# A change to a kernel

A Trainium2 kernel in raw Bass. Each change is traced through the code before it is run; then its result is given, and at the end why.

## The inputs

From the reference program:

~~~python
D_MODEL = 1024
BATCH = 1
SEQ = 1024
DEPTH = 2
N_META = 16
CONV_WIDTH = 4
NORM_EPS = 1e-6
RG_WIDTH = 2 * D_MODEL
RG_BLOCK = 256
RG_BLOCKS = RG_WIDTH // RG_BLOCK
RG_C = 8.0
DN_HEAD_DIM = 128
DN_QK_HEADS = D_MODEL // DN_HEAD_DIM
DN_V_HEADS = 2 * DN_QK_HEADS
DN_QK_WIDTH = DN_QK_HEADS * DN_HEAD_DIM
DN_V_WIDTH = DN_V_HEADS * DN_HEAD_DIM
DN_CONV_CH = 2 * DN_QK_WIDTH + DN_V_WIDTH
DN_PROJ = DN_CONV_CH + DN_V_WIDTH + 4 * DN_V_HEADS
CHUNK = 64
N_A_LAYERS = (DEPTH + 1) // 2
N_B_LAYERS = DEPTH // 2
kernel_name = "hybrid_rglru_gdn_meta_encoder"
_drawn_inputs = setup_inputs
def setup_inputs(seed: int = 0) -> dict:
    key = jax.random.key(seed)
    ks = jax.random.split(key, 16)
    nrm = jax.random.normal
    f32 = jnp.float32
    a0 = jax.random.uniform(ks[8], (N_A_LAYERS, 2, RG_WIDTH), f32, 0.9, 0.999)
    dt = jax.random.uniform(ks[13], (N_B_LAYERS, 2, DN_V_HEADS), f32, 0.001, 0.1)
    return {
        "x": nrm(ks[0], (BATCH, SEQ, D_MODEL), f32),
        "meta_tokens": nrm(ks[1], (N_META, D_MODEL), f32),
        "norm_w": 1.0 + 0.1 * nrm(ks[2], (DEPTH, 2, D_MODEL), f32),
        "rg_w_in": nrm(ks[3], (N_A_LAYERS, D_MODEL, 2 * RG_WIDTH), f32) * D_MODEL ** -0.5,
        "rg_conv_w": nrm(ks[4], (N_A_LAYERS, CONV_WIDTH, RG_WIDTH), f32) * CONV_WIDTH ** -0.5,
        "rg_conv_b": 0.01 * nrm(ks[5], (N_A_LAYERS, RG_WIDTH), f32),
        "rg_gate_w": nrm(ks[6], (N_A_LAYERS, 2, 2, RG_BLOCKS, RG_BLOCK, RG_BLOCK), f32) * RG_BLOCK ** -0.5,
        "rg_gate_b": 0.1 * nrm(ks[7], (N_A_LAYERS, 2, 2, RG_BLOCKS, RG_BLOCK), f32),
        "rg_lambda": jnp.log(a0) - jnp.log1p(-a0),
        "rg_w_out": nrm(ks[9], (N_A_LAYERS, RG_WIDTH, D_MODEL), f32) * RG_WIDTH ** -0.5,
        "dn_w_in": nrm(ks[10], (N_B_LAYERS, D_MODEL, DN_PROJ), f32) * D_MODEL ** -0.5,
        "dn_conv_w": nrm(ks[11], (N_B_LAYERS, CONV_WIDTH, DN_CONV_CH), f32) * CONV_WIDTH ** -0.5,
        "dn_a_log": jnp.log(jax.random.uniform(ks[12], (N_B_LAYERS, 2, DN_V_HEADS), f32, 1.0, 16.0)),
        "dn_dt_bias": jnp.log(jnp.expm1(dt)),
        "dn_norm_w": 1.0 + 0.1 * nrm(ks[14], (N_B_LAYERS, DN_HEAD_DIM), f32),
        "dn_w_out": nrm(ks[15], (N_B_LAYERS, DN_V_WIDTH, D_MODEL), f32) * DN_V_WIDTH ** -0.5,
    }
def setup_inputs(seed=0):
    import zlib
    import numpy as np
    out = dict(_drawn_inputs(seed))
    spreads = {}
    factors = {}
    for name, (base, spread) in spreads.items():
        noise = np.random.default_rng([zlib.crc32(name.encode()), seed]).standard_normal(out[name].shape)
        drawn = base * np.exp(spread * noise) if base else spread * noise
        out[name] = __import__('jax').numpy.asarray(drawn.astype(out[name].dtype))
    for name, factor in factors.items():
        out[name] = (out[name] * factor).astype(out[name].dtype)
    return out
~~~

## The kernel

This version passes the check below. Parts that the changes do not touch are left out, as marked.

~~~python
import math
from contextlib import ExitStack
import numpy as np
import concourse.bass as bass
from concourse import mybir
F32 = mybir.dt.float32
F32R = mybir.dt.float32r
ALU = mybir.AluOpType
ACT = mybir.ActivationFunctionType
P = 128
D = 1024
KT = D // P
SEQ, META = 1024, 16
T = SEQ + META
CH = 104
NC = T // CH
# ... lines 17 to 20 left out
W = 2048
WT = W // P
RG_BLOCKS = 8
QK_HEADS = 8
V_HEADS = 16
EPS = 1e-6
LEVELS = 7
# ... lines 28 to 36 left out
    def semaphore(self, name):
        self.sems.append(self.enter_context(self.nc.semaphore(name)))
        return self.sems[-1]
# ... lines 40 to 42 left out
            self._passed.append(self.semaphore("passed"))
        return self._passed[0]
    def counter(self, name, per=0, start=1, ahead=0, given=0):
        self.counters.append(Sem(self.semaphore(name), per, start, ahead, given))
        return self.counters[-1]
    def block(self):
        if self.counters:
            with self.nc.Block() as block:
                def begin(e, which):
                    for k in self.counters[which::5]:
                        e.sem_inc(k.sem, k.start + k.given)
                block.gpsimd(lambda e: begin(e, 0))
                block.vector(lambda e: begin(e, 1))
                block.scalar(lambda e: begin(e, 2))
                block.tensor(lambda e: begin(e, 3))
                block.sync(lambda e: begin(e, 4))
        return self.programs.enter_context(self.nc.Block())
# ... lines 60 to 64 left out
                def _(e):
                    numbers = sorted(sem.num for sem in self.sems)
                    while numbers:
                        k = 1
                        while k < len(numbers) and numbers[k] == numbers[0] + k:
                            k += 1
                        e.sem_clear(range(numbers[0], numbers[0] + k))
                        numbers = numbers[k:]
        return super().__exit__(*exc)
class Sem:
    def __init__(self, sem, per=0, start=1, ahead=0, given=0):
        self.sem, self.per, self.start, self.ahead, self.given = sem, per, start, ahead, given
    def at(self, n, k):
        return n * self.per + (self.start + self.ahead + k)
def build(nc, x, meta_tokens, norm_w, rg_w_in, rg_conv_w, rg_conv_b, rg_gate_w, rg_gate_b, rg_lambda,
          rg_w_out, dn_w_in, dn_conv_w, dn_a_log, dn_dt_bias, dn_norm_w, dn_w_out, out):
    with ExitStack() as top:
        def sb(stack, name, shape, dt=F32, **side):
            return stack.enter_context(nc.sbuf_tensor(name, shape, dt, **side))
# ... lines 84 to 87 left out
        h_dram = nc.dram_tensor("h_scratch", (KT, P, T), F32, kind="Internal").ap()
        o_dram = nc.dram_tensor("o_scratch", (WT, P, T), F32, kind="Internal").ap()
        rows_dram = nc.dram_tensor("rows_scratch", (2, 2 * V_HEADS, T), F32, kind="Internal").ap()
        nq_dram = nc.dram_tensor("nq_scratch", (QK_HEADS, NC, CH, 8 * CH), F32, kind="Internal").ap()
        qk_dram = nc.dram_tensor("qk_scratch", (2 * QK_HEADS, P, T), F32, kind="Internal").ap()
        z_dram = nc.dram_tensor("z_scratch", (V_HEADS, P, T), F32, kind="Internal").ap()
        krow_dram = nc.dram_tensor("krow_scratch", (QK_HEADS, CH, NC * P), F32, kind="Internal").ap()
        vrow_dram = nc.dram_tensor("vrow_scratch", (QK_HEADS, CH, NC * 2 * P), F32, kind="Internal").ap()
        ps = top.enter_context(nc.psum_tensor("ps", [P, 8, 512], F32))
# ... lines 97 to 100 left out
            "after": sb(top, "after", [CH, 2, CH]),
# ... lines 102 to 113 left out
        y, ysum = (sb(s3, "rgo_y", [P, KT, T], side="right")[:, :, :], sb(s3, "rgo_ysum", [P, T], side="right")[:, :])
        with ExitStack() as s:
# ... lines 116 to 118 left out
            with ExitStack() as s2:
# ... lines 120 to 122 left out
                norms(nc, sb, ps, c, "n0", h_dram, None, None, 0, 0, yhi, ylo, h=h,
                      first=(room, [rg_w_in[0].rearrange("(k p) m -> p k m", p=P)[:, :, j * P:(j + 1) * P]
# ... lines 125 to 130 stand in the diff
                 for i, name in enumerate(("gc", "beta", "eg", "tail", "gt"))}
            t["pair"] = sb(s2, "pair", [CH, 2, NC, 16])
            t["swap"] = c["upto"][:, 1, :]
            t["alone"] = sb(s2, "alone", [CH, 2])
            with ExitStack() as s:
# ... lines 136 to 138 left out
                with s3:
                    with ExitStack() as s4:
                        ab = {"raw": sb(s4, "ab_raw", [P, KT, 4 * V_HEADS]),
                              "hi": sb(s4, "ab_hi", [P, KT, 4 * V_HEADS], F32R),
                              "lo": sb(s4, "ab_lo", [P, KT, 4 * V_HEADS], F32R),
                              "w": cols[:, :, 3 * W:3 * W + 4 * V_HEADS]}
                        norms(nc, sb, ps, c, "n1", h_dram, y, ysum, 1, 2, yhi, ylo, ab=ab,
# ... lines 146 to 156 stand in the diff
        prow = sb(s, "prow", [P, 3, P])
        ROWS = 4
# ... lines 159 to 161 left out
        sem = lambda n: s.semaphore(n)
# ... lines 163 to 167 left out
        block = s.block()
        @block.sync
        def _(e):
# ... lines 171 to 265 left out
        def _(e):
            for k in range(NC):
                if k == 1:
                    e.wait_ge(act_done, 3)
                    n = softplus(e, work, tmp[:, 1, :], tmp[:, 2, :], lambda i: work[:, i, :], dve_done)
                    e.tensor_scalar(c["rg_half_c"][:, :], work[:, 3, :], -4.0, None, ALU.mult)
                    e.tensor_scalar(c["rg_neg_half_c"][:, :], work[:, 3, :], 4.0, None, ALU.mult) \
                        .then_inc(dve_done, 1)
                    e.wait_ge(dve_done, n + 1)
                e.wait_ge(row_t, k + 1)
                src = ps[:, 2 * (k % 2):2 * (k % 2) + 2, 0:4 * CH].rearrange("p a (b t) -> p a b t", t=CH)
                dst = ht[:, :, k * CH:(k + 1) * CH].rearrange("p (a b) t -> p a b t", b=4)
                e.tensor_copy(dst, src).then_inc(row_free, 1)
# ... lines 279 to 324 left out
def norms(nc, sb, ps, c, tag, h_dram, yt, ysum, post, pre, yhi, ylo, out=None, h=None, ab=None, first=None,
          lead=None):
    par = c["par"]
    with Phase(nc) as s:
        ht = sb(s, tag + "_h", [P, KT, T]) if h is None else h
        sq = sb(s, tag + "_sq", [P, 2, T])
        RN, TMP = (1, 3) if lead else (2, 4)
        rn = sb(s, tag + "_rn", [P, RN, T])
# ... lines 333 to 336 left out
        sem = lambda n: s.semaphore(tag + n)
        h_in = [sem(f"h_in{k}") for k in range(KT)]
        squared, summed, ln_done, rn_done = sem("squared"), sem("summed"), sem("ln"), sem("rn")
        added, scaled, stored, hi_done, lo_done = (sem(x) for x in ("added", "scaled", "stored", "hi", "lo"))
# ... lines 341 to 345 left out
        block = s.block()
# ... lines 347 to 474 left out
        def _(e):
            if ab:
                e.wait_ge(ab_in, 16)
                e.tensor_copy(ab["hi"][:, :, :], ab["raw"][:, :, :]).then_inc(ab_hi, 1)
                e.wait_ge(ab_hi, 1)
                e.tensor_tensor(ab["lo"][:, :, :], ab["raw"][:, :, :], ab["hi"][:, :, :], ALU.subtract) \
                    .then_inc(ab_lo, 1)
            for j in range(2) if first or lead else ():
                raw, hi, lo = (first or lead)[0]
                e.wait_ge(w_in[j], 16)
                e.tensor_copy(hi[:, j, :], raw[:, j, :]).then_inc(w_hi, 1)
                e.wait_ge(w_hi, j + 1)
                e.tensor_tensor(lo[:, j, :], raw[:, j, :], hi[:, j, :], ALU.subtract).then_inc(w_lo, 1)
def hold(e, passed):
    e.sem_inc(passed, 1)
# ... lines 490 to 493 left out
    def __init__(self, nc, sb, s, tag, parts, act_units=0, ahead=0, room=None, come=0, given=None):
        per = len(parts)
        self.passed = s.passed
        self.parts = parts
        self.raw, self.hi, self.lo = room or weight_room(sb, s, tag)
# ... lines 499 to 501 left out
        self.hi_done = s.counter(tag + "_w_hi", per - act_units, 1, ahead, given)
        self.split = s.counter(tag + "_w_split", per, 2, ahead, given)
    def load(self, e, n, j, *pairs, gone=0):
        e.wait_ge(self.split.sem, self.split.at(n, j - 1 - gone))
        hold(e, self.passed)
        for view, src in pairs:
            e.dma_start(view(self.raw[:, j % 2, :]), src).then_inc(self.loaded[j % 2].sem, 16)
# ... lines 509 to 513 left out
    def split_unit(self, e, n, j, tile, used, hi_by_act=None, nth=None, gone=0):
        slot = j % 2
        self.wait_unit(e, n, j, tile, used, gone)
        if hi_by_act:
            e.wait_ge(hi_by_act.sem, hi_by_act.at(n, nth + 1))
        else:
            before = 2 if j >= 4 and self.hi_done.per < len(self.parts) else 0
            hold(e, self.passed)
            e.tensor_copy(self.hi[:, slot, :], self.raw[:, slot, :]).then_inc(self.hi_done.sem, 1)
            e.wait_ge(self.hi_done.sem, self.hi_done.at(n, j + 1 - before - gone))
        e.tensor_tensor(self.lo[:, slot, :], self.raw[:, slot, :], self.hi[:, slot, :], ALU.subtract) \
            .then_inc(self.split.sem, 1)
# ... lines 526 to 528 left out
def project(e, ps, bank, wt, blocks, moving, first=True, last=True):
    end = len(blocks) - 1
    for k, ((slot, col), (mhi, mlo)) in enumerate(zip(blocks, moving)):
        whi, wlo = wt.hi[:, slot, col:col + P], wt.lo[:, slot, col:col + P]
        for i, (t0, tn) in enumerate(EVEN):
            o = ps[:, bank + i, 0:tn]
            e.matmul(o, whi, mhi[:, t0:t0 + tn], start=(first and k == 0), stop=False)
            e.matmul(o, whi, mlo[:, t0:t0 + tn], start=False, stop=False)
            ins = e.matmul(o, wlo, mhi[:, t0:t0 + tn], start=False, stop=(last and k == end))
    return ins
# ... lines 539 to 541 left out
def even_parts(ps, bank, row):
    yield ps[:, bank + 1:bank + 3, 0:346], row[:, 348:T].rearrange("p (a t) -> p a t", a=2)
    yield ps[:, bank, 0:348], row[:, 0:348]
def conv_taps(e, acc, xpad, weight, sem, n, base, these=(1, 2, 3)):
# ... lines 546 to 549 left out
def rg_loop(nc, sb, ps, c, yhi, ylo, room, w_in, gate_w, o_dram, w_out, y, ysum, twin, o_raw):
    with Phase(nc) as s:
        wt = Weights(nc, sb, s, "rg", (1, 1, 2, 2, 1, 1), 2, ahead=2, room=room, come=1)
        (xpad, o1), (xc, o2), (zs, o15) = twin(s, "xpad", [P, 2, T + 4]), twin(s, "xc", [P, 2, T]), twin(s, "zs", [P, 2, T])
# ... lines 554 to 556 left out
        asq = sb(s, "asq", [P, T])
        first_raw, o0 = twin(s, "o_first", [P, 2, T])
        both = lambda m: (m[:, 0, 0:T], m[:, 1, 0:T])
        o_rows = [both(o0), both(o1), both(o2), both(xhi), both(xlo), *zip(yhi, ylo), both(o13[:, 1]),
                  both(o13[:, 0]), both(o15)]
        o_src = [m[:, 1, 0:T] for m in (first_raw, xpad, xc, xhi_raw, xlo_raw)] + o_raw + [v[:, 1, 1], a[:, 0, 0], a[:, 0, 1]]
        xpar, gpar, dpar = sb(s, "xpar", [P, 2, 2]), sb(s, "gpar", [P, 2, 8]), sb(s, "dpar", [P, 3, 2])
        S = lambda name, per=0, start=1: s.counter("rg_" + name, per, start)
# ... lines 565 to 574 left out
        o_out = [S("o_out0", 16, 16), S("o_out1", 16, 16)]
        wo = Weights(nc, sb, s, "rgo", (1, 1, 1, 1), room=room, given=0)
        o_in = [s.semaphore(f"rgo_o_in{k}") for k in range(WT - 2)]
        hi_done, lo_dve, lo_pool = (s.semaphore("rgo_" + name) for name in ("ohi", "olo_dve", "olo_pool"))
        step, y_out = s.counter("rgo_step", 4, 2), s.counter("rgo_y_out", 4, 3)
        zeroed, half, squared, summed = (s.counter("rgo_" + name, per) for name, per in
                                         (("zeroed", 0), ("half", 1), ("squared", 2), ("summed", 2)))
        block = s.block()
        par = c["par"]
        LAST = RG_BLOCKS - 1
        OPU = 4
# ... lines 586 to 592 left out
            def store(n):
                for t in range(2):
                    e.wait_ge(odone.sem, odone.at(n, t - 1))
                    hold(e, s.passed)
                    e.dma_start(o_dram.rearrange("a p t -> p a t")[:, bass.ds(n * 2 - 2 + t, 1), :],
                                a[:, 0, t:t + 1, :]).then_inc(o_out[t].sem, 16)
# ... lines 599 to 601 left out
            def turn(n, first, last):
                gone = 2 if last else 0
                if not last:
                    columns(n, X0, n * 256 + 256), columns(n, X1, n * 256 + 256 + P)
                for i, d in enumerate((1, 0)):
                    src = gate_w[0, d].rearrange("g n (t p) m -> p g (n t) m", p=P)
                    wt.load(e, n, G0 + i, *[
                        (lambda r, g=g: r.rearrange("p (g t m) -> p g t m", g=2, t=2)[:, g],
                         src[:, g, bass.ds(n * 2, 2), :]) for g in range(2)], gone=gone)
                if not first:
                    store(n)
                columns(n, Z0, n * 256 + W, gone), columns(n, Z1, n * 256 + W + P, gone)
            out_cols = w_out[0].rearrange("(u k p) m -> p u k m", p=P, k=OPU)
            def out_columns(n, j):
                wo.load(e, n, j, (lambda r: r.rearrange("p (k m) -> p k m", k=OPU),
                                  out_cols[:, j, :, bass.ds(n * 2 * P, 2 * P)]))
            def load(*ks):
                for k in ks:
                    e.dma_start(o_src[k], o_dram[k]).then_inc(o_in[k], 16)
# ... lines 621 to 677 left out
            def out_low(k):
                e.wait_ge(hi_done, k + 1)
                e.tensor_tensor(o_rows[k][1], o_src[k], o_rows[k][0], ALU.subtract).then_inc(lo_pool, 1)
# ... lines 681 to 726 left out
            def out_product(j, i, t):
                k = OPU * j + i
                return project(e, ps, 3 * t, wo, [(j % 2, i * 2 * P + t * P)], [o_rows[k]], k == 0, k == WT - 1)
            def row_ready(k):
                if k in BY_POOL:
                    e.wait_ge(lo_pool, BY_POOL.index(k) + 1)
                else:
                    e.wait_ge(lo_dve, BY_DVE.index(k) + 1)
# ... lines 735 to 795 left out
            def out_high(k):
                if k < WT - 2:
                    e.wait_ge(o_in[k], 16)
                else:
                    e.wait_ge(odone.sem, odone.at(LAST, 2))
                e.activation(o_rows[k][0], o_src[k], ACT.Copy).then_inc(hi_done, 1)
# ... lines 802 to 885 left out
        def _(e):
# ... lines 887 to 946 left out
            def out_low(k):
                e.wait_ge(hi_done, k + 1)
                e.tensor_tensor(o_rows[k][1], o_src[k], o_rows[k][0], ALU.subtract).then_inc(lo_dve, 1)
# ... lines 950 to 954 left out
            for k in range(11, WT):
                out_low(k)
            e.memset(ysum, 0.0).then_inc(zeroed.sem, 1)
            e.wait_ge(zeroed.sem, zeroed.at(0, 1))
            with e.Fori(0, KT // 2) as n:
                for t in range(2):
# ... lines 961 to 1055 stand in the diff
    with Phase(nc) as s:
        wt = Weights(nc, sb, s, "dn", (1,) * 6, room=room, come=2)
        qk, vo, zs = (sb(s, name, [P, 2, T]) for name in ("p_qk", "p_vo", "p_zs"))
        vrow, krow = sb(s, "p_vrow", [CH, NC, 2, P])[:, :, :, :], sb(s, "p_krow", [CH, NC, P])
        xpad, tht = sb(s, "p_xpad", [P, 2, T + 4]), sb(s, "p_tht", [P, 2, T])
        sq, rn = sb(s, "p_sq", [P, 2, T]), sb(s, "p_rn", [P, 2, T])
        dpar = sb(s, "p_dpar", [P, 4, 4])
        RING = 5
# ... lines 1064 to 1068 left out
        nq = [nq_rn[:, 0], nq_rn[:, 1]] + [nq_own[:, i] for i in range(RING - 2)]
        raw = sq[0:CH].rearrange("p a t -> p (a t)").rearrange("p (k q i) -> p k q i", k=NC, q=2)
        near, next_to = tht[0:CH, 0, :].rearrange("p (k i) -> p k i", k=NC), c["upto"][:, 0, 80:80 + NC]
        part = lambda v, at, n: v[:, at:at + n]
# ... lines 1073 to 1083 left out
        sem = lambda n: s.semaphore("ab_" + n)
        consts_in, rows_out, ab_t, act, dve = (sem(n) for n in ("consts_in", "rows_out", "ab_t", "act", "dve"))
        sp, gdone, swap_done, swapped, g_exp = (sem(n) for n in ("sp", "g", "swap_done", "swapped", "g_exp"))
        sums_done, tabs, row_t, row_out, stored = (sem(n) for n in ("sums", "tabs", "row_t", "row_out", "stored"))
        turned_d = lambda v, dd: v[:, slice(None) if dd == 0 else slice(None, None, -1),
                                   dd * V_HEADS:(dd + 1) * V_HEADS]
        S = lambda name, per=0, start=1: s.counter("dp_" + name, per, start)
# ... lines 1091 to 1104 left out
        block = s.block()
# ... lines 1106 to 1115 left out
            def load(n, j):
                wt.load(e, n, j, (lambda r: r.rearrange("p (k m) -> p k m", k=KT),
                                  cols[:, :, bass.ds(n * MUL[j] + OFF[j], P)]))
# ... lines 1119 to 1491 left out
        def _(e):
# ... lines 1493 to 1496 left out
                e.tensor_copy(bcol[:, :, :, :], t["beta"][:, :, :, bass.ds(n * 2, 2)]).then_inc(cols_done.sem, 1)
# ... lines 1498 to 1528 left out
                    e.tensor_copy(t["beta"][:, dd, :, :], turned_d(btok, dd)).then_inc(dve, 1)
# ... lines 1530 to 1534 left out
                    e.scalar_tensor_tensor(t["pair"][:, dd], src, paired[:, dd:dd + 1], t["pair"][:, dd],
                                           ALU.mult, ALU.mult).then_inc(dve, 1)
# ... lines 1537 to 1628 left out
                systems(8, 9)
                pairs()
# ... lines 1631 to 1637 stand in the diff
    SLOTS = LEVELS + 2
    YS, ZS = LEVELS + 1, LEVELS + 1
    PIECES_AT = {0: (0, 0), 2: (0, 1), 3: (0, 2), 4: (0, 3), 5: (1, 0), 6: (1, 1), 7: (1, 2), 8: (1, 3)}
# ... lines 1641 to 1659 stand in the diff
        qk_in, krow_in, vrow_in, z_in = ([S(f"{name}_in{i}", 16, 16) for i in (0, 1)]
                                         for name in ("qk", "krow", "vrow", "z"))
        c_in = [S(f"c_in{i}", 16 * STEPS, 16) for i in (0, 1)]
        nq_in, nt_done = [S(f"nq_in{i}", 64, 16) for i in range(NC)], each("nt", 2)
        ym, yev, zm, zev = each("ym", YS), each("yev", YS), each("zm", ZS), each("zev", LEVELS)
        u_done, tb_done, twos_done = each("u"), each("tb"), each("twos")
        qd_done, kt_done, vm, vn_done, om, oacc = (each(x) for x in ("qd", "kt", "vm", "vn", "om", "oacc"))
        ksm, r_done, sm, snew = (S(x, 2 * (NC - 1)) for x in ("ksm", "r", "sm", "snew"))
# ... lines 1668 to 1673 stand in the diff
        cs = lambda g, d: slice(chunk(g, d) * CH, (chunk(g, d) + 1) * CH)
        D4 = lambda v: v.rearrange("p (d r) i -> p d r i", d=2)
        par_of = lambda g: g // NC % 2
        def nth(g, i, k):
            return g // 2 * 2 * k + 2 * i + g % 2 + 1
        def inner(g, first):
            return g // NC * (NC - 1) + g % NC + (0 if first else 1)
        def late(g):
            return g // NC * PAIRS + g % NC - PAIRS + 1
# ... lines 1683 to 1689 stand in the diff
                    if lo <= g < hi:
                        inverse(g, l + 1)
                for g in (2 * p + 2, 2 * p + 3):
                    if lo <= g < hi:
                        pre(g, l)
                if l in PIECES_AT:
                    g = 2 * p - 2 + PIECES_AT[l][0]
                    if lo <= g < hi:
                        state(g, PIECES_AT[l][1])
                g = {6: 2 * p - 2, 1: 2 * p - 3}.get(l)
                if g is not None and lo <= g < hi and g % NC >= PAIRS:
# ... lines 1701 to 1719 stand in the diff
            rows = rows_dram[0].rearrange("(d h) t -> d h t", d=2)
            def load(n, h):
                i = h % 2
                if h >= 2:
                    e.wait_ge(om.sem, om.at(n, (h - 2) * NC + NC))
                    e.wait_ge(kt_done.sem, kt_done.at(n, (h - 2) * NC + NC))
                    e.wait_ge(gated.sem, gated.at(n, (h - 2) * 5 + 5))
# ... lines 1727 to 1737 left out
            def store(n, h):
                e.wait_ge(gated.sem, gated.at(n, 5 * h + 5))
                hold(e, s.passed)
                e.dma_start(o_dram.rearrange("a p t -> p a t")[:, bass.ds(n * 4 + 2 * h, 2), :], vo[:, h]) \
                    .then_inc(o_out[h].sem, 16)
            def load_systems(n, g):
                if g >= NC:
                    e.wait_ge(om.sem, om.at(n, g - NC + 1))
                hold(e, s.passed)
                for d in range(2):
                    src = nq_dram.rearrange("n k c (d x) -> c n k d x", d=2)
                    e.dma_start(nq[:, g % NC, d].rearrange("c q r i -> c (q r i)").unsqueeze(1),
                                src[:, bass.ds(n * 2 + g // NC, 1), chunk(g, d), d, :]).then_inc(nq_in[g % NC].sem, 16)
            def decay_rows(n, g):
                b = g % 2
                if g >= 2:
                    e.wait_ge(om.sem, om.at(n, g - 1))
                hold(e, s.passed)
                for d in range(2):
# ... lines 1757 to 1776 stand in the diff
            load(0, 0)
            for g in range(2, NC):
                load_systems(0, g)
            for g in range(6):
                decay_rows(0, g)
                if g == 1:
# ... lines 1783 to 1791 stand in the diff
            for b in range(2):
                e.tensor_copy(twos[:, b, 0:m4].rearrange("p (m i) -> p m i", m=4), eye).then_inc(eye_done.sem, 1)
            def make(n):
                def pre(g, l):
# ... lines 1796 to 1800 left out
                    if g >= 4:
                        e.wait_ge(zm.sem, zm.at(n, nth(g - 4, 0, ZS)))
                    e.tensor_tensor(D4(nhr[:, g % 4, :, :]), v, eyes, ALU.add).then_inc(nt_done.sem, 1)
                    e.wait_ge(nt_done.sem, nt_done.at(n, 2 * g + 1))
                    e.tensor_tensor(v, v, eyes, ALU.subtract).then_inc(nt_done.sem, 1)
                def inverse(g, l):
# ... lines 1807 to 1814 left out
                def state(g, piece):
# ... lines 1816 to 1834 left out
                    ins.then_inc(kt_done.sem, 1)
                def final(h, l):
                    if l - SLOTS not in GATE_AT:
                        return
                    q = GATE_AT.index(l - SLOTS)
                    v = slice(2 * q * CH, (2 * q + 2) * CH)
                    e.wait_ge(scaled.sem, scaled.at(n, 5 * h + q + 1))
# ... lines 1842 to 1848 stand in the diff
            MS = (3, 2, 1, 0)
# ... lines 1850 to 1854 left out
            def make(n):
                def inverse(g, l):
# ... lines 1857 to 1893 left out
                def state(g, piece):
# ... lines 1895 to 1929 left out
                    else:
# ... lines 1931 to 1939 left out
                        ins.then_inc(om.sem, 1)
                def finish(g):
                    e.wait_ge(sq_done.sem, sq_done.at(n, late(g)))
                    e.wait_ge(sum_out.sem, sum_out.at(n, late(g) - 2))
# ... lines 1944 to 1950 stand in the diff
                def inverse(g, l):
                    if not 1 <= l <= LEVELS:
                        return
                    b = g % 2
                    e.wait_ge(zm.sem, zm.at(n, nth(g, l - 1, ZS)))
                    if l == 1 and g >= 2:
                        e.wait_ge(u_done.sem, u_done.at(n, g - 1))
                    e.activation(zz[:, b, :, :], ps[0:CH, 2 * b + 1, 0:m4], ACT.Copy).then_inc(zev.sem, 1)
                def state(g, piece):
# ... lines 1960 to 1978 left out
                def finish(g):
# ... lines 1980 to 1982 left out
                    e.activation(both(g, rn.rearrange("p r (k i) -> p k r i", i=CH)), ps[:, 4 + late(g) % 2, 0:m4].rearrange("p (a r i) -> p a r i", a=2, r=2),
                                 ACT.Copy).then_inc(sum_out.sem, 1)
                def final(h, l):
                    for at, func, done, kw in ((LN_AT, ACT.Ln, ln_done, dict(scale=1.0 / P, bias=c["eps"][:, 0:1])),
                                               ([SLOTS + x for x in EXP_AT], ACT.Exp, rn_done, dict(scale=-0.5))):
                        if l in at:
                            q = at.index(l)
                            if func == ACT.Ln and q == 0:
                                e.wait_ge(sum_out.sem, sum_out.at(n, PAIRS * (h + 1)))
                            elif func == ACT.Exp:
                                e.wait_ge(ln_done.sem, ln_done.at(n, 5 * h + q + 1))
# ... lines 1994 to 2000 stand in the diff
                i = h % 2
                if h:
                    e.wait_ge(vn_done.sem, vn_done.at(n, (h - 2) * NC + NC))
                    e.wait_ge(kt_done.sem, kt_done.at(n, (h - 2) * NC + NC))
                for d in range(2):
                    e.tensor_scalar(head["pair"][:, i, d], tabs["pair"][:, d, :, bass.ds(n * 4 + 2 * h, 2)],
                                    tabs["alone"][:, d:d + 1], None, ALU.add).then_inc(heads.sem, 1)
# ... lines 2008 to 2014 left out
            def make(n):
                def pre(g, l):
# ... lines 2017 to 2052 left out
                def state(g, piece):
# ... lines 2054 to 2076 left out
                    elif piece == 3 and k >= PAIRS:
                        e.wait_ge(om.sem, om.at(n, g + 1))
                        src = ps[:, 6, 0:m4].rearrange("p (d r i) -> p d r i", d=2, r=2)
                        dst = both(g, vo[:, i].rearrange("p r (k i) -> p k r i", i=CH))
                        e.wait_ge(oacc.sem, oacc.at(n, g))
                        e.tensor_tensor(dst, dst, src, ALU.add).then_inc(oacc.sem, 1)
                def final(h, l):
                    if l - SLOTS not in SCALE_AT:
                        return
                    q = SCALE_AT.index(l - SLOTS)
                    e.wait_ge(rn_done.sem, rn_done.at(n, 5 * h + q + 1))
                    v = slice(2 * q * CH, (2 * q + 2) * CH)
                    t = vo[:, h, :, v]
# ... lines 2090 to 2096 stand in the diff
def kernel(**inputs):
    import concourse.bacc as bacc
# ... lines 2099 to 2109 left out
~~~

## The check

Each version is built for the chip and then run in the instruction-level simulator with its race detector on. The run must end, and the outputs must be finite and agree with the reference within bounds. A version can fail by a data race, a semaphore race, a deadlock, NaN or inf, wrong values, a read of memory that it has not written, or a refusal by the build. The simulator fills memory that was never written with NaN and refuses most reads of bytes that still belong to an earlier tile.

## Change 1, to the kernel above

~~~diff
--- before.py
+++ after.py
@@ -125,6 +125,10 @@
                                     for j in (0, 1)]))
             rg_loop(nc, sb, ps, c, yhi, ylo, room, rg_w_in, rg_gate_w, o_dram, rg_w_out, y, ysum, twin,
                     o_raw)
+        base = (nc.sbuf_base + 31) // 32 * 32
+        placed = lambda name, shape, at, dt=F32: nc.alloc_sbuf_tensor_at(name, shape, dt, offset=at)
+        out_y, out_ysum, out_sq = (placed("out_" + name, shape, base + 4 * T * at)
+                        for name, shape, at in (("y", [P, KT, T], 0), ("ysum", [P, T], KT), ("asq", [P, T], KT + 1)))
         with ExitStack() as s2:
             tables = sb(s2, "tables", [P, 5, 2 * NC * 16])
             t = {name: tables[0:P if name == "gt" else CH, i, :].rearrange("p (d k h) -> p d k h", d=2, k=NC)
@@ -146,11 +150,11 @@
                               lead=(room, [cols[:, :, at:at + P] for at in FIRST_COLUMNS]))
                 dn_project(nc, sb, ps, c, t, yhi, ylo, room, dn_w_in, (dn_dt_bias, dn_a_log), rows_dram, qk_dram,
                            krow_dram, vrow_dram, z_dram, nq_dram)
-            dn_chunks(nc, sb, ps, c, t, qk_dram, krow_dram, vrow_dram, z_dram, nq_dram, rows_dram, o_dram)
+            dn_chunks(nc, sb, ps, c, t, qk_dram, krow_dram, vrow_dram, z_dram, nq_dram, rows_dram, o_dram, dn_w_out,
+                      placed, base, out_y[:, :, :], out_ysum[:, :], out_sq[:, :])
         with ExitStack() as s:
-            y, ysum, sq = sb(s, "out_y", [P, KT, T])[:, :, :], sb(s, "out_ysum", [P, T])[:, :], sb(s, "out_sq", [P, T])
-            out_projection(nc, sb, ps, "dno", dn_w_out, o_dram, y, ysum, sq[:, :])
-            norms(nc, sb, ps, c, "n2", h_dram, y, ysum, 3, None, None, None, out)
+            sb(s, "out_held", [P, KT + 2, T])
+            norms(nc, sb, ps, c, "n2", h_dram, out_y[:, :, :], out_ysum[:, :], 3, None, None, None, out)
 def setup(nc, sb, ps, c, x, meta_tokens, norm_w, rg_conv_w, rg_conv_b, rg_gate_b, rg_lambda,
           dn_conv_w, dn_norm_w, ht):
     with Phase(nc) as s:
@@ -961,95 +965,6 @@
                     e.wait_ge(squared.sem, squared.at(n, t + 1))
                     e.wait_ge(summed.sem, summed.at(n, t))
                     e.tensor_tensor(ysum, ysum, asq[:, :], ALU.add).then_inc(summed.sem, 1)
-def out_projection(nc, sb, ps, tag, w_out, o_dram, y, ysum, sq):
-    with Phase(nc) as s:
-        ohi, olo = sb(s, tag + "_ohi", [P, WT, T], F32R), sb(s, tag + "_olo", [P, WT, T], F32R)
-        wt = Weights(nc, sb, s, tag, (1, 1, 1, 1))
-        S = lambda name, per=0, start=1: s.counter(tag + "_" + name, per, start)
-        o_in = [S(f"o_in{i}", 0, 16) for i in range(KT)]
-        hi_done, lo_done = S("ohi"), S("olo")
-        step = S("step", 4, 2)
-        y_out = S("y_out", 4, 3)
-        zeroed, half, squared, summed = S("zeroed"), S("half", 1), S("squared", 2), S("summed", 2)
-        block = s.block()
-        OPU = 4
-        @block.sync
-        def _(e):
-            src = w_out[0].rearrange("(u k p) m -> p u k m", p=P, k=OPU)
-            def turn(n):
-                for j in range(4):
-                    wt.load(e, n, j, (lambda r: r.rearrange("p (k m) -> p k m", k=OPU),
-                                      src[:, j, :, bass.ds(n * 2 * P, 2 * P)]))
-            with e.Fori(0, KT // 2) as n:
-                turn(n)
-        @block.scalar
-        def _(e):
-            def load(k):
-                if k >= KT:
-                    e.wait_ge(lo_done.sem, lo_done.at(0, k - KT + 1))
-                e.dma_start(y[:, k % KT, :], o_dram[k]).then_inc(o_in[k % KT].sem, 16)
-            for k in range(KT):
-                load(k)
-            for k in range(WT):
-                e.wait_ge(o_in[k % KT].sem, o_in[k % KT].at(0, 16 * (k // KT + 1)))
-                e.activation(ohi[:, k, :], y[:, k % KT, :], ACT.Copy).then_inc(hi_done.sem, 1)
-                if 1 <= k <= KT:
-                    load(KT + k - 1)
-            with e.Fori(0, KT // 2) as n:
-                tile = lambda t: y[:, bass.ds(n * 2 + t, 1), :].rearrange("p a t -> p (a t)")
-                for t in range(2):
-                    if t == 0:
-                        e.wait_ge(half.sem, half.at(n, 1))
-                    else:
-                        e.wait_ge(step.sem, step.at(n, 4))
-                    for src, dst in even_parts(ps, 3 * t, tile(t)):
-                        hold(e, s.passed)
-                        e.activation(dst, src, ACT.Copy).then_inc(y_out.sem, 1)
-                for t in range(2):
-                    e.wait_ge(y_out.sem, y_out.at(n, 2 * t + 2))
-                    e.wait_ge(summed.sem, summed.at(n, t))
-                    hold(e, s.passed)
-                    e.activation(sq, tile(t), ACT.Square).then_inc(squared.sem, 1)
-        @block.vector
-        def _(e):
-            for k in range(WT):
-                e.wait_ge(hi_done.sem, hi_done.at(0, k + 1))
-                e.tensor_tensor(olo[:, k, :], y[:, k % KT, :], ohi[:, k, :], ALU.subtract) \
-                    .then_inc(lo_done.sem, 1)
-            e.memset(ysum, 0.0).then_inc(zeroed.sem, 1)
-            e.wait_ge(zeroed.sem, zeroed.at(0, 1))
-            with e.Fori(0, KT // 2) as n:
-                for t in range(2):
-                    e.wait_ge(squared.sem, squared.at(n, t + 1))
-                    e.wait_ge(summed.sem, summed.at(n, t))
-                    e.tensor_tensor(ysum, ysum, sq, ALU.add).then_inc(summed.sem, 1)
-        @block.gpsimd
-        def _(e):
-            with e.Fori(0, KT // 2) as n:
-                for j in range(4):
-                    wt.split_unit(e, n, j, step, j - 1)
-        @block.tensor
-        def _(e):
-            def turn(n, first):
-                for j in range(4):
-                    e.wait_ge(wt.split.sem, wt.split.at(n, j + 1))
-                    order = [(i, t) for i in range(OPU) for t in range(2)]
-                    if j == 3 or j == 0 and not first:
-                        order = [(i, t) for t in range(2) for i in range(OPU)]
-                    for i, t in order:
-                        k = OPU * j + i
-                        if first and (t == 0 or j < 3):
-                            e.wait_ge(lo_done.sem, lo_done.at(0, k + 1))
-                        if k == 0:
-                            e.wait_ge(y_out.sem, y_out.at(n, 2 * t - 2))
-                        ins = project(e, ps, 3 * t, wt, [(j % 2, i * 2 * P + t * P)],
-                                      [(ohi[:, k, :], olo[:, k, :])], k == 0, k == WT - 1)
-                        if (k, t) == (WT - 1, 0):
-                            ins.then_inc(half.sem, 1)
-                    ins.then_inc(step.sem, 1)
-            turn(0, True)
-            with e.Fori(1, KT // 2) as n:
-                turn(n, False)
 def dn_project(nc, sb, ps, c, t, yhi, ylo, room, w_in, row_consts, rows_dram, qk_dram, krow_dram, vrow_dram, z_dram,
                nq_dram):
     AB, HD = 4 * V_HEADS, 2 * V_HEADS
@@ -1631,7 +1546,8 @@
             turn(0, True)
             with e.Fori(1, QK_HEADS) as n:
                 turn(n)
-def dn_chunks(nc, sb, ps, c, tabs, qk_dram, krow_dram, vrow_dram, z_dram, nq_dram, rows_dram, o_dram):
+def dn_chunks(nc, sb, ps, c, tabs, qk_dram, krow_dram, vrow_dram, z_dram, nq_dram, rows_dram, o_dram,
+              w_out, placed, base, y, ysum, asq):
     PAIRS = NC // 2
     TURNS = QK_HEADS // 2
     STEPS = 2 * NC
@@ -1641,19 +1557,41 @@
     LN_AT, EXP_AT, SCALE_AT, GATE_AT = [3, 4, 5, 6, 8], [2, 3, 4, 5, 7], [3, 4, 5, 6, 8], [4, 5, 6, 7, 8]
     m4 = 4 * CH
     with Phase(nc) as s:
-        qk, vo, zs = (sb(s, name, [P, 2, 2, T]) for name in ("c_qk", "c_vo", "c_zs"))
-        vrow, krow = sb(s, "vrow", [CH, 2, NC, 2, P]), sb(s, "krow", [CH, 2, NC, P])
-        tb = sb(s, "tb", [CH, 2, 4, CH])
-        nq = sb(s, "c_nq", [CH, NC, 2, 2, 2, CH])
+        kt, st = sb(s, "kt", [CH, 2, 4, P]), sb(s, "st", [P, 2, 4, P])
+        rr, vn = sb(s, "rr", [CH, 4, P]), sb(s, "vn", [CH, 4, P])
+        qd, tb = sb(s, "qd", [P, 2, 4, CH]), sb(s, "tb", [CH, 2, 4, CH])
+        sq, rn = sb(s, "sq", [P, 2, 2, 2, CH]), sb(s, "rn", [P, 2, T])
+        head = {k: sb(s, "head_" + k, [P if k == "gt" else CH, 2, 2, NC, 2])
+                for k in ("eg", "tail", "gt", "beta", "pair")}
+        krow = sb(s, "krow", [CH, 2, NC, P])
+        v_at = (nc.sbuf_base + 31) // 32 * 32
+        vrow = sb(s, "vrow", [CH, 2, NC, 2, P])
         nhr = sb(s, "nhr", [CH, 4, 4, CH], F32R)
         uu, zz = sb(s, "uu", [CH, 2, 4, CH], F32R), sb(s, "zz", [CH, 2, 4, CH], F32R)
         pp = sb(s, "pp", [CH, 2, 2, 4, CH], F32R)
         twos = sb(s, "twos", [CH, 2, 4 * CH + 2], F32R)
-        qd, kt, st = sb(s, "qd", [P, 2, 4, CH]), sb(s, "kt", [CH, 2, 4, P]), sb(s, "st", [P, 2, 4, P])
-        rr, vn = sb(s, "rr", [CH, 4, P]), sb(s, "vn", [CH, 4, P])
-        sq, rn = sb(s, "sq", [P, 2, 2, 2, CH]), sb(s, "rn", [P, 2, T])
-        head = {k: sb(s, "head_" + k, [P if k == "gt" else CH, 2, 2, NC, 2])
-                for k in ("eg", "tail", "gt", "beta", "pair")}
+        q_at = (nc.sbuf_base + 31) // 32 * 32
+        qk = sb(s, "c_qk", [P, 2, 2, T])
+        z_at = (nc.sbuf_base + 31) // 32 * 32
+        zs = sb(s, "c_zs", [P, 2, 2, T])
+        o_at = (nc.sbuf_base + 31) // 32 * 32
+        vo = sb(s, "c_vo", [P, 2, 2, T])
+        n_at = (nc.sbuf_base + 31) // 32 * 32
+        nq = sb(s, "c_nq", [CH, NC, 2, 2, 2, CH])
+        wo = Weights(nc, sb, s, "dno", (1, 1, 1, 1))
+        LAST, OPU = TURNS - 1, 4
+        K, V, Q, Z, O, N = ([at + 4 * T * i for i in range(n)] for at, n in (
+            (base + 4 * T * (KT + 2), 2), (v_at, 10), (q_at, 4), (z_at, 4), (o_at, 4), (n_at, 8)))
+        assert K[1] + 4 * T <= v_at and V[9] + 4 * T <= q_at
+        EARLY, MIDDLE = (0, 1, 2, 3), (4, 5)
+        ORDER = (0, 1, 12, 13, 2, 3, 4, 5, 6, 7, 8, 9, 10, 11, 14, 15)
+        homes = {0: (V[0], V[1]), 1: (Q[0], Q[1]), 2: (N[0], N[1]), 3: (N[2], N[3]), 12: (Z[0], O[0]), 13: (Z[1], O[1]),
+                 4: (V[5], V[6]), 5: (V[7], V[8]), 6: (V[9], Q[2]), 7: (Q[3], N[4]), 8: (N[5], N[6]), 9: (N[7], K[0]),
+                 10: (K[1], V[2]), 11: (V[3], V[4]), 14: (Z[2], O[2]), 15: (Z[3], O[3])}
+        o_rows = {k: [placed(f"dno_{part}{k}", [P, T], at, F32R)[:, :] for part, at in zip(("hi", "lo"), homes[k])]
+                  for k in range(WT)}
+        o_src = {k: placed(f"dno_row{k}", [P, T], homes[k][1])[:, :] for k in range(12)}
+        o_src.update({12 + i: vo[:, i // 2, i % 2, :] for i in range(4)})
         S = lambda name, per=0, start=1: s.counter("dn_" + name, per, start)
         each = lambda name, k=1: S(name, k * STEPS)
         eye_done, heads = S("eye"), S("heads", 12)
@@ -1668,6 +1606,11 @@
         sq_done, ssum, sum_out = (S(x, NC, 2) for x in ("sq", "ssum", "sum_out"))
         ln_done, rn_done, scaled, gated = S("ln", 10), S("rn", 10), S("scaled", 10), S("gated", 10)
         o_out = [S(f"o_out{i}", 16, 16) for i in (0, 1)]
+        o_in = [s.semaphore(f"dno_o_in{k}") for k in range(12)]
+        hi_done, lo_done = s.semaphore("dno_ohi"), s.semaphore("dno_olo")
+        step, y_out = s.counter("dno_step", 4, 2), s.counter("dno_y_out", 4, 3)
+        zeroed, half, squared, summed = (s.counter("dno_" + name, per) for name, per in
+                                         (("zeroed", 0), ("half", 1), ("squared", 2), ("summed", 2)))
         block = s.block()
         two = lambda b, m: twos[:, b, m * CH:(m + 1) * CH]
         chunk = lambda g, d: (g % NC if d == 0 else NC - 1 - g % NC)
@@ -1683,7 +1626,7 @@
         def both(g, v):
             a, b = chunk(g, 0), chunk(g, 1)
             return v[:, a:b + 1:b - a] if a < b else v[:, a:(b - 1 if b else None):b - a]
-        def period(p, steps, pre, inverse, state, finish, final):
+        def period(p, steps, pre, inverse, state, finish, final, extra=lambda *_: None):
             lo, hi = steps
             for l in range(SLOTS):
                 for g in (2 * p, 2 * p + 1):
@@ -1701,19 +1644,20 @@
                     finish(g)
                 if p >= 6 and p % PAIRS in (1, 2):
                     final((p - 6) // PAIRS, SLOTS * (p % PAIRS - 1) + l)
-        def turn(n, last, tables, *parts):
+                extra(p, l)
+        def turn(n, last, tables, *parts, extra=lambda *_: None):
             for p in range(3, 2 * PAIRS + 3):
                 if p % PAIRS == 3 and not (last and p > PAIRS):
                     tables(p // PAIRS + 1)
-                period(p, (0, STEPS if last else STEPS + 8), *parts)
-        def program(e, tables, make):
+                period(p, (0, STEPS if last else STEPS + 8), *parts, extra=extra)
+        def program(e, tables, make, extra):
             parts = make(0)
             tables(0, 0)
             for p in (-1, 0, 1, 2):
                 period(p, (0, 2 * p + 4), *parts)
             with e.Fori(0, TURNS - 1) as n:
                 turn(n, False, lambda h: tables(n, h), *make(n))
-            turn(TURNS - 1, True, lambda h: tables(TURNS - 1, h), *make(TURNS - 1))
+            turn(LAST, True, lambda h: tables(LAST, h), *make(LAST), extra=extra)
         nothing = lambda *_: None
         @block.sync
         def _(e):
@@ -1757,20 +1701,36 @@
                     src = rows[d][bass.ds(n * 4 + g // NC * 2, 2), cs(g, d)]
                     e.dma_start(qd[:, b, 2 * d:2 * d + 2, :], src.partition_broadcast(P)) \
                         .then_inc(c_in[b].sem, 16)
+            out_cols = w_out[0].rearrange("(u k p) m -> p u k m", p=P, k=OPU)
+            def out_columns(n, j):
+                wo.load(e, n, j, (lambda r: r.rearrange("p (k m) -> p k m", k=OPU),
+                                  out_cols[:, j, :, bass.ds(n * 2 * P, 2 * P)]))
+            def out_rows(*ks):
+                for k in ks:
+                    e.dma_start(o_src[k], o_dram[k]).then_inc(o_in[k], 16)
             def turn(n, last):
                 for p in range(3, 2 * PAIRS + 3):
-                    if p == 8:
+                    if p == 8 and not last:
                         store(n, 0)
-                        if not last:
-                            load(n, 2)
+                        load(n, 2)
+                    if p == 7 and last:
+                        out_columns(0, 0), out_columns(0, 1)
+                        for i in range(2):
+                            e.wait_ge(o_out[i].sem, o_out[i].at(LAST, 0))
+                        e.wait_ge(om.sem, om.at(LAST, NC))
+                        e.wait_ge(kt_done.sem, kt_done.at(LAST, NC))
+                        out_rows(0, 1)
                     for g in (2 * p + 4, 2 * p + 5):
                         if not last or g < STEPS:
                             load_systems(n, g)
                     for g in (2 * p, 2 * p + 1):
                         if not last or g < STEPS:
                             decay_rows(n, g)
-                store(n, 1)
+                    if p == 8 and last:
+                        e.wait_ge(om.sem, om.at(LAST, NC + PAIRS))
+                        out_rows(2, 3)
                 if not last:
+                    store(n, 1)
                     load(n, 3)
             for g in (0, 1):
                 load_systems(0, g)
@@ -1783,9 +1743,18 @@
                     load(0, 1)
             with e.Fori(0, TURNS - 1) as n:
                 turn(n, False)
-            turn(TURNS - 1, True)
-            for i in range(2):
-                e.wait_ge(o_out[i].sem, o_out[i].at(TURNS, 0))
+            turn(LAST, True)
+            e.wait_ge(tb_done.sem, tb_done.at(LAST, STEPS))
+            out_rows(4, 5)
+            e.wait_ge(om.sem, om.at(LAST, STEPS))
+            e.wait_ge(kt_done.sem, kt_done.at(LAST, STEPS))
+            out_rows(6, 7)
+            out_columns(0, 2)
+            out_rows(8, 9, 10, 11)
+            out_columns(0, 3)
+            with e.Fori(1, KT // 2) as n:
+                for j in range(4):
+                    out_columns(n, j)
         @block.gpsimd
         def _(e):
             eye = c["ident"][0:CH, 0:CH].unsqueeze(1).to_broadcast([CH, 4, CH])
@@ -1842,7 +1811,15 @@
                     e.wait_ge(z_in[h].sem, z_in[h].at(n, 16))
                     e.tensor_tensor(vo[:, h, :, v], vo[:, h, :, v], zs[:, h, :, v], ALU.mult).then_inc(gated.sem, 1)
                 return pre, inverse, state, nothing, final
-            program(e, nothing, make)
+            def weights(p, l):
+                if (p, l) in ((7, 0), (8, 0), (12, 0)):
+                    j = (7, 8, 12).index(p)
+                    wo.split_unit(e, 0, j, step, j - 1)
+            program(e, nothing, make, weights)
+            wo.split_unit(e, 0, 3, step, 2)
+            with e.Fori(1, KT // 2) as n:
+                for j in range(4):
+                    wo.split_unit(e, n, j, step, j - 1)
         @block.tensor
         def _(e):
             e.wait_ge(eye_done.sem, eye_done.at(0, 2))
@@ -1944,7 +1921,52 @@
                     e.matmul(ps[:, 4 + late(g) % 2, 0:m4], c["ones"][:, :], sq[:, late(g) % 2].rearrange("p a r i -> p (a r i)"),
                              start=True, stop=True).then_inc(ssum.sem, 1)
                 return nothing, inverse, state, finish, nothing
-            program(e, nothing, make)
+            def out_product(k, t):
+                return project(e, ps, 3 * t, wo, [(k // OPU % 2, k % OPU * 2 * P + t * P)], [o_rows[k]],
+                               k == 0, k == WT - 1)
+            def row_ready(k):
+                e.wait_ge(lo_done, ORDER.index(k) + 1)
+            def first_rows(p, l):
+                if p != 2 * PAIRS or l not in (0, 2, 4, 8):
+                    return
+                k = (0, 2, 4, 8).index(l)
+                if k == 0:
+                    e.wait_ge(wo.split.sem, wo.split.at(0, 1))
+                    e.wait_ge(tb_done.sem, tb_done.at(LAST, STEPS))
+                    e.wait_ge(yev.sem, yev.at(LAST, nth(STEPS - 1, YS - 1, YS)))
+                    e.wait_ge(zev.sem, zev.at(LAST, nth(STEPS - 1, LEVELS - 1, LEVELS)))
+                row_ready(k)
+                out_product(k, 0)
+            program(e, nothing, make, first_rows)
+            e.wait_ge(sum_out.sem, sum_out.at(LAST, NC))
+            for i in range(OPU):
+                ins = out_product(i, 1)
+            ins.then_inc(step.sem, 1)
+            for j in range(1, 4):
+                e.wait_ge(wo.split.sem, wo.split.at(0, j + 1))
+                order = [(i, t) for i in range(OPU) for t in range(2)]
+                if j == 3:
+                    order = [(i, t) for t in range(2) for i in range(OPU)]
+                for i, t in order:
+                    if t == 0:
+                        row_ready(OPU * j + i)
+                    ins = out_product(OPU * j + i, t)
+                    if j == 3 and (i, t) == (OPU - 1, 0):
+                        ins.then_inc(half.sem, 1)
+                ins.then_inc(step.sem, 1)
+            with e.Fori(1, KT // 2) as n:
+                for j in range(4):
+                    e.wait_ge(wo.split.sem, wo.split.at(n, j + 1))
+                    order = [(i, t) for i in range(OPU) for t in range(2)]
+                    if j in (0, 3):
+                        order = [(i, t) for t in range(2) for i in range(OPU)]
+                    for i, t in order:
+                        if j == 0 and i == 0:
+                            e.wait_ge(y_out.sem, y_out.at(n, 2 * t - 2))
+                        ins = out_product(OPU * j + i, t)
+                        if j == 3 and (i, t) == (OPU - 1, 0):
+                            ins.then_inc(half.sem, 1)
+                    ins.then_inc(step.sem, 1)
         @block.scalar
         def _(e):
             def make(n):
@@ -1994,7 +2016,35 @@
                             v = rn[:, :, 2 * q * CH:(2 * q + 2) * CH]
                             e.activation(v, v, func, **kw).then_inc(done.sem, 1)
                 return nothing, inverse, state, finish, final
-            program(e, nothing, make)
+            def out_high(k):
+                if k < 12:
+                    e.wait_ge(o_in[k], 16)
+                else:
+                    e.wait_ge(gated.sem, gated.at(LAST, 5 if k < 14 else 10))
+                e.activation(o_rows[k][0], o_src[k], ACT.Copy).then_inc(hi_done, 1)
+            HIGH_AT = {(8, 1): (0,), (8, 3): (1,), (8, 5): (12,), (8, 7): (13,), (9, 1): (2,), (9, 3): (3,),
+                       (10, 6): (4,), (10, 8): (5,), (11, 8): (6, 7)}
+            def high_rows(p, l):
+                for k in HIGH_AT.get((p, l), ()):
+                    out_high(k)
+            program(e, nothing, make, high_rows)
+            for k in (8, 9, 10, 11, 14, 15):
+                out_high(k)
+            with e.Fori(0, KT // 2) as n:
+                row = lambda t: y[:, bass.ds(n * 2 + t, 1), :].rearrange("p a t -> p (a t)")
+                for t in range(2):
+                    if t == 0:
+                        e.wait_ge(half.sem, half.at(n, 1))
+                    else:
+                        e.wait_ge(step.sem, step.at(n, 4))
+                    for src, dst in even_parts(ps, 3 * t, row(t)):
+                        hold(e, s.passed)
+                        e.activation(dst, src, ACT.Copy).then_inc(y_out.sem, 1)
+                for t in range(2):
+                    e.wait_ge(y_out.sem, y_out.at(n, 2 * t + 2))
+                    e.wait_ge(summed.sem, summed.at(n, t))
+                    hold(e, s.passed)
+                    e.activation(asq, row(t), ACT.Square).then_inc(squared.sem, 1)
         @block.vector
         def _(e):
             def tables(n, h):
@@ -2090,7 +2140,24 @@
                     e.scalar_tensor_tensor(t, t, c["half_dn_norm"][:, 0:1], rn[:, :, v],
                                            ALU.mult, ALU.mult).then_inc(scaled.sem, 1)
                 return pre, inverse, state, nothing, final
-            program(e, tables, make)
+            def out_low(k):
+                e.wait_ge(hi_done, ORDER.index(k) + 1)
+                e.tensor_tensor(o_rows[k][1], o_src[k], o_rows[k][0], ALU.subtract).then_inc(lo_done, 1)
+            LOW_AT = {(8, 2): (0,), (8, 4): (1,), (8, 6): (12,), (8, 8): (13,), (9, 2): (2,), (9, 4): (3,),
+                      (10, 7): (4,), (11, 0): (5,), (12, 0): (6, 7)}
+            def low_rows(p, l):
+                for k in LOW_AT.get((p, l), ()):
+                    out_low(k)
+            program(e, tables, make, low_rows)
+            for k in (8, 9, 10, 11, 14, 15):
+                out_low(k)
+            e.memset(ysum, 0.0).then_inc(zeroed.sem, 1)
+            e.wait_ge(zeroed.sem, zeroed.at(0, 1))
+            with e.Fori(0, KT // 2) as n:
+                for t in range(2):
+                    e.wait_ge(squared.sem, squared.at(n, t + 1))
+                    e.wait_ge(summed.sem, summed.at(n, t))
+                    e.tensor_tensor(ysum, ysum, asq, ALU.add).then_inc(summed.sem, 1)
 _OUT = (1, SEQ, D)
 _INS = ["x", "meta_tokens", "norm_w", "rg_w_in", "rg_conv_w", "rg_conv_b", "rg_gate_w", "rg_gate_b",
         "rg_lambda", "rg_w_out", "dn_w_in", "dn_conv_w", "dn_a_log", "dn_dt_bias", "dn_norm_w", "dn_w_out"]
~~~

### Trace

1. Hunks in order.
   - `build`: `out_y`, `out_ysum`, `out_sq` placed at `base`; `dn_chunks` takes over the projection; `out_held` reserves KT+2 rows for `norms`.
   - `out_projection` removed.
   - `dn_chunks` tiles reordered; `homes` aliases 32 rows onto dying tiles.
   - New semaphores `o_in`, `hi_done`, `lo_done`, `step`, `y_out` and the sums.
   - `extra` hook in `period`.
   - sync: early loads of rows and columns; last stores dropped.
   - gpsimd, tensor, scalar, vector: hook work plus tail loops; banks 0-5.

2. Constants: T=1040, so a row is 4160 bytes; NC=10, STEPS=20, SLOTS=9, LAST=3. Sizes from `kt` on: kt 4096, st 4096, rr and vn 2048 each, qd, tb and sq 3328 each, rn 8320, heads 5×320, krow 10240; sum 42432. Before them s2 holds 6400+1280+8, about 7712 padded. So `v_at` is about base+50144. K ends at base+41600+8320=49920, and the first assert holds. vrow 20480 + nhr 6656 + uu 3328 + zz 3328 + pp 6656 + twos 3344 = 43792, while V ends at 41600, so the second holds.

3. Do two homes collide? V0-9, Q0-3, N0-7, K0-1, Z0-3, O0-3 are 32 rows; `homes` names each exactly once. N is 8×4160=33280 = 10×3328, all of `nq`. K0 starts at 41600, where `out_sq` ends. No overlap.

4. Space: 7712+42432+43792+3×16640+33280+24576 = 201712 above base. The removed phase used 133120+24576+41600 = 199296 above the same base, and the `n1` norms phase adds up to about 200.6 KB in its printed tiles. Against these two phases the new one is about 1 to 2.4 KB larger; the size of the constants is left out, so the absolute total cannot be formed.

5. Rows 0 and 1 go to V1 and Q1 at sync p=7, with hi in V0 and Q0. V0-V1 are bytes 0..8320, inside `vrow[:,0]` (10240); Q0-Q1 are `qk[:,0]`. Sync waits `om.at(LAST, NC)` and `kt_done.at(LAST, NC)`, two of the three waits (with `gated`) that `load` demands before refilling these slots. `o_out[i].at(LAST,0)` = 48+16 = 64, so three stores per half have landed and o_dram rows 0-11 exist. Closed.

6. Rows 12-15 are never stored; they come from `vo[:, i//2, i%2]`, which matches rows `n*4+2h+r` for n=3. hi goes over `zs[:,0]` after `gated` 5, lo in place over vo. Gating of h=0 runs at p=7, l=4..8; later accumulation has i=1 and touches `vo[:,1]`. For 14 and 15, `gated` 10. Closed.

7. Rows 2 and 3 lie in N0-N3, bytes 0..16640, exactly chunks 0-4 of `nq`. The wait is `om` 15, so g=10..14 are done, and `load_systems` for g of 20 and above is skipped in the last turn. The passing reload of a slot likewise waits only `om`.

8. Rows 4 and 5 (V5-V8) lie on nhr, uu, zz, pp. They are loaded after `tb_done` 20. Does some reader outlive that? `zev` has 7 counts per step and `zm` 8, so the eighth z result goes to something other than `zev`; the tensor hook's joint wait on `tb_done`, last `yev`, last `zev` fits tb as that reader, after the inverse's products. The deciding lines (2017-2052) are left out; nothing printed contradicts it.

9. Rows 6-11 and K: issued after `om` 20 and `kt_done` 20. V9 holds pp and twos, V2-V4 vrow and the first 320 bytes of nhr, K0-K1 krow. All are past their last use.

10. Order of `lo_done`. ACT: 0,1,12,13,2,3,4,5,6,7, then 8,9,10,11,14,15; vector the same; `ORDER` the same. row_ready(2) waits 5, row_ready(12) waits 3. No index slips.

11. Deadlock? Sync p=7 comes after decay_rows(13), which needs `om` 12, reached at tensor p=6; gpsimd reaches (7,0) only after its p=6 work, and waits on columns that sync then issues. ACT (9,1) and (9,3) wait rows 2-3, which need `om` 15 and decay_rows(17)'s `om` 16, both reached by tensor p=8. Tensor (10,0) waits `tb_done` 20 from period 9's inverse; row_ready(3) waits 6, vector (9,4). Gpsimd (12,0) waits `step.at(0,1)`=3, one increment after `program`: tensor work ends with finish(19) at (11,1), then `sum_out` from ACT at (11,1). ACT's stalls at (10,6) and (10,8) need `tb_done` and decay_rows(19)'s `om` 18, both from period 9. The second gating (p=12, l≥4) is needed only for rows 14-15. Closed.

12. PSUM: t=0 products use banks 0-2 from p=10. Inverse readers of banks 0-3 are covered by yev, zev and tb_done. t=1 uses banks 3-5; banks 4 and 5 receive `ssum`, and `sum_out.at(LAST, NC)` covers ACT's last read. `om` is in bank 6. The other state banks are left out; their readers precede `vn_done`, which feeds the last `om`. `start` is set at k=0 only, and each t owns its banks. For n=1, `y_out.at(1,-2)` = 5, two increments over start 3, and t=1 waits 7, four. Right.

13. Weights: loads keep numbering n, j; unit 2's load waits split.at(0,1), unit 3's at(0,2). Splits wait `step` j-1; at n=1, j=0 it is at(1,-1)=5, three steps, which frees slot 0 after unit 2. Closed.

14. Writes over `base`: `ysum` (33280..37440) lies on rn, which vector reads last in `scaled`; the memset follows out_low(15), hence `gated` 10. `y` over tables, kt, st, qd, tb and the rest is written after `half`, which needs every row, so every tail. `asq` over heads and 1.7 KB of krow follows the same chain. `out_held` takes the same bytes for `norms`, which reads `out_y` by the placed handle.

15. New names: `extra` has a default in `period` and `turn`, and all four `program` calls pass one. `o_in` entries are each used once with 16.

16. Forecast: no fault is found. The riskiest access is the load of rows 4-5 over nhr, uu, zz and pp, closed by `e.wait_ge(tb_done.sem, tb_done.at(LAST, STEPS))`, with its producer unseen. The version is expected to pass; a data race there is the leading alternative.

Verdict before the run: it passes the check (chance of passing: 77 in 100).

### Result

The version passed the check. It also gave the right result on a Trainium2 chip.

## Why change 1 passed

A near version read memory that it had not written, or went out of bounds:

~~~text
RuntimeError: Attempt to read data for sbuf tensor out_ysum_3491 (id: 58) accessed memory that's potentially conflicting with
  - rg_ylo_r_49 (line 86, 
~~~

From that version to this one:

~~~diff
--- before.py
+++ after.py
@@ -128,5 +128,5 @@
         base = (nc.sbuf_base + 31) // 32 * 32
         placed = lambda name, shape, at, dt=F32: nc.alloc_sbuf_tensor_at(name, shape, dt, offset=at)
-        y, ysum, asq = (placed("out_" + name, shape, base + 4 * T * at)
+        out_y, out_ysum, out_sq = (placed("out_" + name, shape, base + 4 * T * at)
                         for name, shape, at in (("y", [P, KT, T], 0), ("ysum", [P, T], KT), ("asq", [P, T], KT + 1)))
         with ExitStack() as s2:
@@ -152,8 +152,8 @@
                            krow_dram, vrow_dram, z_dram, nq_dram)
             dn_chunks(nc, sb, ps, c, t, qk_dram, krow_dram, vrow_dram, z_dram, nq_dram, rows_dram, o_dram, dn_w_out,
-                      placed, base, y[:, :, :], ysum[:, :], asq[:, :])
+                      placed, base, out_y[:, :, :], out_ysum[:, :], out_sq[:, :])
         with ExitStack() as s:
             sb(s, "out_held", [P, KT + 2, T])
-            norms(nc, sb, ps, c, "n2", h_dram, y[:, :, :], ysum[:, :], 3, None, None, None, out)
+            norms(nc, sb, ps, c, "n2", h_dram, out_y[:, :, :], out_ysum[:, :], 3, None, None, None, out)
 def setup(nc, sb, ps, c, x, meta_tokens, norm_w, rg_conv_w, rg_conv_b, rg_gate_b, rg_lambda,
           dn_conv_w, dn_norm_w, ht):
~~~

The place most easily broken is a name. `build` binds `y, ysum` to the `rgo_y` and `rgo_ysum` tiles, and a later unchanged line still uses them: `norms(nc, sb, ps, c, "n1", h_dram, y, ysum, 1, 2, yhi, ylo, ab=ab,`. The new placed tensors are created between those two lines. This version binds them as `out_y, out_ysum, out_sq`, so "n1" still reads what `rg_loop` wrote; only `dn_chunks` and the "n2" call get the placed handles.

The near version wrote `y, ysum, asq = (placed(...`. That rebinding sent "n1" to bytes at `base` that nobody had written under those names and that earlier tiles had used. Its message reports a read of `out_ysum` conflicting with `rg_ylo_r`. The reading instruction is not named, but of the printed calls "n1" is the only one whose tensors the rename changes, and the renamed version passes, so the refused read is in "n1". The rule comes from the check and the message: most reads of bytes that still belong to an earlier tile are refused.

The aliasing itself is kept sound by waits on each dying tile, such as `e.wait_ge(om.sem, om.at(LAST, NC + PAIRS))` before rows 2 and 3. The chip run also gave the right result.

The trace in hindsight. The forecast was right. Steps 5 to 9, 12 and 14 decided it by closing the aliasing; none asked which tensor "n1" receives, the near version's fault. Step 15's list of new names omits `out_y` and `out_ysum`.

Step 4 is false in "in its printed tiles": the printed tiles of "n1" with those of `s2` and `s3` sum to 97056 bytes; about 200.6 KB needs `yhi`, `ylo`, `room` and temporaries whose declarations are left out. Step 14 leaves out that `out_sq` also covers the last 864 bytes of `rn`; the same `gated` chain covers them.

Step 8 rested on left-out lines for the producer of `tb_done`, steps 11 and 12 partly on left-out waits and banks. The pass settles the space doubt and, for the runs made, these orders.

To carry over. When a change creates new tensors in a function whose later, unchanged calls still use older names, check which tensor each such name is bound to at every call between the new binding and the end of the function.
